# A change to a kernel

A Trainium2 kernel in raw Bass. Each change is traced through the code before it is run; then its result is given, and at the end why.

## The inputs

From the reference program:

~~~python
D_MODEL = 1024
BATCH = 1
SEQ = 256
DEPTH = 1
NSA_WIDTH = D_MODEL // 2
POOL_WIDTH = D_MODEL // 4
SGU_WIDTH = D_MODEL // 4
MIX_WIDTH = NSA_WIDTH + POOL_WIDTH + SGU_WIDTH
NSA_HEADS = 8
NSA_KV_GROUPS = 2
HEADS_PER_GROUP = NSA_HEADS // NSA_KV_GROUPS
HEAD_DIM = NSA_WIDTH // NSA_HEADS
KV_WIDTH = NSA_KV_GROUPS * HEAD_DIM
GATE_WIDTH = NSA_HEADS * 3
CMP_STRIDE = 16
CMP_LEN = 2 * CMP_STRIDE
CMP_HIDDEN = 2 * HEAD_DIM
SEL_BLOCK = 64
SEL_TOPK = 16
N_LOCAL_SEL = 2
SEL_RATIO = SEL_BLOCK // CMP_STRIDE
SEL_AGG = (1.0, 2.0, 2.0, 2.0, 1.0)
FORCE_SCORE = 1e9
WINDOW = 512
Q_BLOCK = 128
REL_BUCKETS = 32
REL_MAX_DIST = 1024
POOL_WINDOWS = (2, 4, 8, 16)
POOL_GROUPS = len(POOL_WINDOWS)
POOL_CH = POOL_WIDTH // POOL_GROUPS
SGU_GROUPS = 4
SGU_CH = SGU_WIDTH // SGU_GROUPS
SGU_CHUNK = 128
IN_WIDTHS = (NSA_WIDTH, KV_WIDTH, KV_WIDTH, KV_WIDTH, KV_WIDTH, KV_WIDTH, KV_WIDTH,
             GATE_WIDTH, POOL_WIDTH, SGU_WIDTH, SGU_WIDTH)
MEM_LEN = 256
def setup_inputs(seed=0):
    out = dict(first_inputs(seed))
    for name, value in second_inputs(seed + 1).items():
        if name != "x":
            out[name + "_2"] = value
    return out
def setup_inputs(seed=0):
    import zlib
    import numpy as np
    out = dict(_drawn_inputs(seed))
    spreads = {}
    factors = {'cmp_b1': 8.0,
     'cmp_b2': 8.0,
     'sgu_norm_b': 8.0,
     'conv_b': 6.864,
     'mlstm_head_norm_w_2': 7.432}
    for name, (base, spread) in spreads.items():
        noise = np.random.default_rng([zlib.crc32(name.encode()), seed]).standard_normal(out[name].shape)
        drawn = base * np.exp(spread * noise) if base else spread * noise
        out[name] = __import__('jax').numpy.asarray(drawn.astype(out[name].dtype))
    for name, factor in factors.items():
        out[name] = (out[name] * factor).astype(out[name].dtype)
    return out
~~~

## The kernel

This version passes the check below. Parts that the changes do not touch are left out, as marked.

~~~python
from contextlib import ExitStack
import concourse.bass as bass
from concourse import mybir
F32 = mybir.dt.float32
F32R = mybir.dt.float32r
ALU = mybir.AluOpType
ACT = mybir.ActivationFunctionType
AX = mybir.AxisListType
P = 128
S = 256
META = 16
T = META + S
D = 1024
KT = D // P
# ... lines 15 to 19 left out
E_TILES = 16
# ... lines 21 to 27 left out
EDGE, PITCH, FRAME = 48, 320, 64
# ... lines 29 to 31 left out
_LAYOUT = [("kc", 1), ("vc", 1), ("vsw", 2), ("ks", 1), ("kw", 1), ("qa", 1), ("cmp", 4), ("qb", 3), ("gates", 1), ("sgu_v", 2), ("sgu_u", 2),
           ("pool", 2), ("mk", 8), ("sgu_mix", 0), ("pool_mix", 0), ("w_out", 8), ("mv", 4), ("mq", 8), ("mv2", 4),
           ("mo", 8), ("up", 44), ("down", 22), ("conv_in", 64), ("conv_out", 16), ("lgates", 1), ("lk", 8),
           ("lq", 8), ("lv", 16), ("oz", 32), ("lout", 16)]
CHUNK = {}
NCHUNKS = 0
for _name, _n in _LAYOUT:
    CHUNK[_name] = NCHUNKS
    NCHUNKS += _n
_TILES = dict(sgu_v=1, cmp=1, vsw=1, sgu_mix=1, pool_mix=2, mv=2, mv2=2, mo=2, down=2, conv_out=8, lout=2, oz=8)
TILE = {}
_t = 0
for _name, _n in _LAYOUT:
    TILE[_name] = _t
# ... lines 46 to 81 left out
        self.eng, self.sem, self.count = eng, sem, 0
# ... lines 83 to 97 left out
def build(nc, weights, x_in, mem_in, meta_in, params, final_gain, rel_bias, onehot, out, bias_rows):
    with ExitStack() as ctx:
        def sb(name, shape, dt=F32):
            return ctx.enter_context(nc.sbuf_tensor(name, shape, dt))
        def sem(name):
            return ctx.enter_context(nc.semaphore(name))
# ... lines 104 to 115 left out
        AH = sb("AH", [P, FRAME + E_TILES * PITCH], F32R)
        AL = sb("AL", [P, FRAME + E_TILES * PITCH], F32R)
# ... lines 118 to 132 left out
        def ar(off, *dims):
            n = 1
            for d in dims:
                n *= d
            v = AR[:, off:off + n]
            if len(dims) == 1:
                return v
            if len(dims) == 2:
                return v.rearrange("p (a b) -> p a b", a=dims[0])
            if len(dims) == 3:
                return v.rearrange("p (a b c) -> p a b c", a=dims[0], b=dims[1])
            return v.rearrange("p (a b c d) -> p a b c d", a=dims[0], b=dims[1], c=dims[2])
# ... lines 145 to 158 left out
        vcmp = ar(7472, GROUPS, HD)
        Sc = ar(7840, 2, HEADS, NCMP)
        gT = ar(8080, S)
        gtok = ar(8336, 2, 24)
# ... lines 163 to 169 stand in the diff
        mv = ar(10508, 2, 2)
        rs2 = ar(10512, 2)
        mx4 = ar(10516, 4)
        sm4 = ar(10520, 4)
# ... lines 174 to 180 left out
        squares = [ar(at, 512) for at in (3072, 4608, 5120, 5632)]
# ... lines 182 to 186 left out
        yv = Y[:, :, :].rearrange("p a b -> p (a b)")
        pT = yv[:, 0:544].rearrange("p (a b) -> p a b", a=2)
        wA = yv[:, 544:1088].rearrange("p (a b) -> p a b", a=2)
        wB = yv[:, 1088:1632].rearrange("p (a b) -> p a b", a=2)
# ... lines 191 to 198 stand in the diff
        Ut = ar(1536, 2, S)
        cT = ar(0, T)
        CX = ar(512, T + 2)
        SZ = ar(1024, T)
# ... lines 203 to 208 left out
        def heads_of(part):
            flat = part[:, :, :].rearrange("p a b -> p (a b)") if len(part.shape) == 3 else part
            return flat[:, 0:LHEADS * V_PITCH].rearrange("p (h c) -> p h c", h=LHEADS)[:, :, 0:L_COLS]
        VHI, VLO = [heads_of(part) for part in (XH, XL)], [heads_of(part) for part in (AH, AL)]
# ... lines 213 to 254 left out
        PTB = psum("turned", 1024)
        OB = [psum("outs0", 512), psum("outs1", 512)]
        def spread(w):
            return OB[0][:, 0:w]
        def spread_mem():
            return PTB[:, 512:512 + S]
# ... lines 261 to 290 left out
            sem("sgu_gelu"), sem("sgu_var"), sem("sgu_root"), sem("sgu_normed"), sem("sgu_mixed"))
        pool_padded, pool_diff, pool_mixed = sem("pool_padded"), sem("pool_diff"), sem("pool_mixed")
        sgu_gated, mix_hi, mix_lo, kc_zero = sem("sgu_gated"), sem("mix_hi"), sem("mix_lo"), sem("kc_zero")
        gate_turned = sem("gate_turned")
        cs_ready, cs_shifted, cs_exp, cp_ready, cp_turned, cp_copied = (
# ... lines 296 to 301 stand in the diff
        c_sig = sem("c_sig")
        g_raw, g_ln, g_rows, g_turned, g_cols = (
            sem("g_raw"), sem("g_ln"), sem("g_rows"), sem("g_turned"), sem("g_cols"))
        g_split, em_ready, l_tails, rows_zero = sem("g_split"), sem("em_ready"), sem("l_tails"), sem("rows_zero")
        l_vturned, l_vhi, l_vcopied = sem("l_vturned"), sem("l_vhi"), sem("l_vcopied")
# ... lines 307 to 318 left out
        def acc(t):
            return ACC[t % 2]
        def wide_acc(name, r, w):
            return acc(TILE[name] + r)[:, 0:w] if r < 2 else SC[:, (r - 2) * 512:(r - 2) * 512 + w]
        def pool_part(r, j):
            rows = slice(r * HD, (r + 1) * HD)
            return rows, acc(TILE["pool_mix"] + r)[rows, j * S:(j + 1) * S]
        def out_acc(m):
            return (SC[:, 0:S], SC[:, 512:512 + S], OB[0][:, 0:S])[m] if m < EARLY else acc(TILE["w_out"] + m)[:, 0:S]
        def turned_rows(k):
            return PTB[:, span(k, S)] if k < 4 else OB[(k - 4) // 2][:, span(k % 2, S)]
# ... lines 330 to 337 left out
        def freed(ins, t):
            ins.then_inc(evacuated[t % 2], 1)
# ... lines 340 to 342 left out
        def tile_cols(k, w):
            at = EDGE + k * (S if w == S else PITCH)
            return slice(at, at + w) if isinstance(k, int) else bass.ds(at, w)
        def a_hi(k, w=S):
            return AH[:, tile_cols(k, w)]
        def a_lo(k, w=S):
            return AL[:, tile_cols(k, w)]
# ... lines 350 to 353 left out
        def l_in(part, lo):
            return lambda k: part[:, EDGE + (8 + k) * PITCH + lo:EDGE + (8 + k) * PITCH + T]
        def l_out(part, e):
            h, v = e // 4, e % 4
            return (VHI if part is AH else VLO)[v // 2][:, h, v % 2 * S:(v % 2 + 1) * S]
        def v_cols(w):
            return slice(w * P, (w + 1) * P) if w < 2 else slice(258 + (w - 2) * P, 258 + (w - 1) * P)
        def num_acc(q, half):
            w = 258 if half == 0 else S
            return OB[half][:, 0:w] if q == 0 else PTB[:, half * 512:half * 512 + w]
# ... lines 364 to 406 left out
        def _(pool):
            chain = Chain(pool, pool_steps)
            def sum_squares(ready, lo):
                ready(0)
                for m in range(1, KT - 1):
                    ready(m)
                    ins = nc.gpsimd.tensor_tensor(SS[:, lo:T], SQ[:, 0, lo:T] if m == 1 else SS[:, lo:T], SQ[:, m, lo:T], ALU.add)
# ... lines 414 to 416 left out
            def rest(pre, lo, h, l):
                for k in range(1, KT, 2):
                    pool.wait_ge(normed_hi, 8 * pre + k + 1)
                    nc.gpsimd.tensor_tensor(l(k), SQ[:, k, lo:T], h(k).bitcast(F32), ALU.subtract).then_inc(rest_pool, 1)
# ... lines 421 to 456 left out
            def ffn_pool(p, i, hidden, rest):
# ... lines 458 to 461 left out
                nc.gpsimd.tensor_tensor(rest, Ft[:, p % 2, :], hidden.bitcast(F32), ALU.subtract).then_inc(act_lo, 1)
# ... lines 463 to 482 left out
            for h in range(LHEADS):
                for at in (S, 2 * S):
                    pool.wait_ge(l_decay, 3 * h + 1 + at // S)
# ... lines 486 to 490 left out
        def _(act):
            chain = Chain(act, act_steps)
            def hi(n, i=0):
# ... lines 494 to 496 left out
                nc.scalar.activation(w_hi[:, n % SLOTS, :], raw[:, n % SLOTS, :], ACT.Copy).then_inc(hi_ready, 1)
            def ahead(n, i=0):
                if n + AHEAD < NCHUNKS:
                    hi(n + AHEAD, i)
            def load_root():
                nc.scalar.activation(small[:, 157:158], eps_col, ACT.Sqrt)
            def take_token_root(e):
                act.wait_ge(stat_ready, e + 1)
                nc.scalar.activation(token_root, OB[1][:, 0:2], ACT.Sqrt, bias=eps_col).then_inc(root_ready, 1)
# ... lines 506 to 510 left out
            def keep_rstd(e, w):
                act.wait_ge(rstd_spread, e + 1)
                nc.scalar.activation(rstd[:, T - w:T], spread(w), ACT.Copy).then_inc(rstd_ready, 1)
            def to_hi(pre, lo, dst, k):
                act.wait_ge(normed, k + 1)
                nc.scalar.activation(dst(k), SQ[:, k, lo:T], ACT.Copy).then_inc(normed_hi, 1)
            def to_hi_and_square(lo, u, gain, fill=None):
                for k in range(0, KT, 2):
                    for j in (k, k + 1):
                        act.wait_ge(x_updated, KT * u + j + 1)
                        nc.scalar.activation(XH[:, j, X_EDGE:X_EDGE + T - lo], XR[:, j, lo:T], ACT.Copy, scale=col(gain, j)).then_inc(raw_hi, 1)
# ... lines 522 to 524 left out
            def to_y(t, m, gain, n, src=None):
# ... lines 526 to 532 left out
                else:
                    wait_chunk(act, n)
                    nc.scalar.activation(Y[:, m, META:T], src, ACT.Copy, scale=col(gain, m)).then_inc(y_ready, 1)
                    freed(nc.scalar.activation(SQ[:, m, META:T], src, ACT.Square), t)
            def rows_norm(name, u, per):
                n, t = CHUNK[name], TILE[name]
                for c in range(2 * per):
                    ahead(n + c)
                    if c == per:
                        wait_chunk(act, n + per - 1)
                        for b in range(2):
                            nc.scalar.activation(sqv[:, span(b, 512)], acc(t + b)[:, :], ACT.Square,
# ... lines 545 to 557 left out
                for part in range(2):
                    last = nc.scalar.activation(y_rows[:, 1, span(part, S)], acc(t + 1)[:, span(part, S)], ACT.Copy,
                                                scale=row_rstd[:, 1:2])
                    if part == 0:
                        last.then_inc(rows_left, 1)
                freed(last, t + 1)
# ... lines 564 to 568 left out
            for k in range(KT):
                if k % 4 == 0:
                    act.wait_ge(x_loaded[k // 4], 16)
                nc.scalar.activation(XH[:, k, X_EDGE:X_EDGE + T - META], XR[:, k, META:T], ACT.Copy, scale=col("g_mix_pre", k)).then_inc(normed_hi, 1)
# ... lines 573 to 582 left out
            nc.scalar.activation(rstd_tok, OB[0][:, S:S + 2], ACT.Copy).then_inc(token_rstd, 1)
            def shift(v, name):
                wait_evacuated(act, TILE[name])
                for g in range(GROUPS):
                    nc.scalar.activation(KC2[HD:P, v, g, 0:S - 1], KC2[0:HD, v, g, 1:S], ACT.Copy).then_inc(shifted, 1)
# ... lines 588 to 591 left out
            nc.scalar.activation(AH[:, 2048:3072], RF[:, :, :, :, :].rearrange("p a b c d -> p (a b c d)"), ACT.Copy).then_inc(rf_hi, 1)
# ... lines 593 to 596 left out
            nc.scalar.activation(vec[0:HEADS, :], PTB[0:HEADS, 512:1024], ACT.Copy).then_inc(bias_copied, 1)
            hi(9)
            def swap(j, name):
                wait_evacuated(act, TILE[name])
                for a, b in ((0, HD), (HD, 0)):
                    nc.scalar.activation(kS[a:a + HD, j, :], kT[b:b + HD, j, :], ACT.Copy).then_inc(swapped, 1)
            hi(10)
            take_root(NORM_MEM, S, loaded=True, stat=PTB)
# ... lines 605 to 612 left out
            nc.scalar.activation(rstd_m[:, 0:S], spread_mem(), ACT.Copy).then_inc(mem_rstd, 1)
            act.wait_ge(cmp_hidden, 1)
            nc.scalar.activation(hk, OB[1][:, 0:32], ACT.Gelu_apprx_tanh, bias=col("cmp_b1", 0)).then_inc(cmp_copied, 1)
            act.wait_ge(hc_zero, 1)
            for r in range(4):
                nc.scalar.activation(hc[:, :, r, 0:NCMP], OB[0][:, 0:32].rearrange("p (g c) -> p g c", g=2)[:, :, 0:NCMP],
# ... lines 619 to 627 left out
            def out_hi(j):
                act.wait_ge(outs, j + 1)
                nc.scalar.activation(a_hi(j), OB[j % 2][:, 0:S], ACT.Copy).then_inc(act_hi, 1)
            def fill_act(h):
                if h == 0:
                    t = TILE["sgu_v"]
                    wait_chunk(act, CHUNK["sgu_v"] + 1)
                    for b in range(2):
                        last = nc.scalar.activation(vg[:, b, :], acc(t)[:, b * S:(b + 1) * S], ACT.Copy, scale=rstd_tok[:, b:b + 1])
                        if b == 0:
                            chain.note(last)
                    freed(last, t)
                    act.wait_ge(cp_turned, 1)
                    nc.scalar.activation(PcT[:, :, :], OB[0][:, 0:512].rearrange("p (g t) -> p g t", g=2),
                                         ACT.Copy).then_inc(cp_copied, 1)
# ... lines 643 to 646 left out
                if h == 2:
                    act.wait_ge(sgu_var, 1)
                    nc.scalar.activation(rs2, mv[:, :, 1], ACT.Sqrt, bias=eps_col).then_inc(sgu_root, 1)
            def keep_mem_keys(c):
                n, t = CHUNK["mk"] + c, TILE["mk"] + c
                wait_chunk(act, n)
                freed(nc.scalar.activation(KTm[:, c, :], acc(t)[:, 0:S], ACT.Copy), t)
            for h in range(HEADS):
# ... lines 655 to 677 left out
                if h == 0:
                    act.wait_ge(mem_normed, 1)
                    nc.scalar.activation(MH[:, :, :], mem_raw, ACT.Copy).then_inc(mem_hi, 1)
# ... lines 681 to 683 left out
                nc.scalar.activation(PTx[:, :, :], PTB[:, :].rearrange("p (b t) -> p b t", b=2)[:, :, 0:384],
                                     ACT.Copy).then_inc(copied, 1)
# ... lines 686 to 689 left out
            for j in range(2):
                nc.scalar.activation(a_hi(6 + j), vg[:, j, :], ACT.Copy).then_inc(mix_hi, 1)
            act.wait_ge(pool_mixed, 1)
            for r in range(2):
                for j in range(2):
                    rows, mixed = pool_part(r, j)
                    nc.scalar.activation(a_hi(4 + j)[rows], mixed, ACT.Copy, scale=col("pool_scale", j)[rows]).then_inc(mix_hi, 1)
            out_hi(3)
            for m in range(KT):
                n, t = CHUNK["w_out"] + m, TILE["w_out"] + m
                ahead(n)
                to_y(t, m, "g_mix_post", n, out_acc(m))
            def v_act(name, q):
# ... lines 703 to 710 stand in the diff
                if q == 1:
                    ahead(CHUNK["mv"] + 1)
                if q == 2:
                    v_act("mv", 0)
            to_hi_and_square(META, 0, "g_mem_pre", mv_fill)
            ahead(CHUNK["mv"] + 2)
            take_root(NORM_X1, S, loaded=True)
            v_act("mv", 1)
            ahead(CHUNK["mv"] + 3)
# ... lines 720 to 728 left out
                    if b < 1:
                        chain.link(last)
                last.then_inc(m_exped, 1)
            def m_copy(h):
# ... lines 733 to 739 stand in the diff
                nc.scalar.activation(AH[:, EDGE + 2 * h * S:EDGE + (2 * h + 2) * S], OB[h % 2][:, :], ACT.Copy).then_inc(act_hi, 1)
            for m in range(KT):
                ahead(CHUNK["mq"] + m)
                if m in (4, 5):
# ... lines 744 to 749 left out
            ahead(CHUNK["mv2"])
            m_exp(3)
            v_act("mv2", 0)
            m_hi(1)
            ahead(CHUNK["mv2"] + 1)
            ahead(CHUNK["mv2"] + 2)
            m_copy(2)
            v_act("mv2", 1)
            ahead(CHUNK["mv2"] + 3)
# ... lines 759 to 785 left out
            def ffn_hidden(p, i, dst):
                act.wait_ge(act_ready, p + 1 + 2 * i)
                nc.scalar.activation(dst, Ft[:, p % 2, :], ACT.Copy).then_inc(act_hi, 1)
# ... lines 789 to 808 left out
            def conv_act(i, order=range(4)):
# ... lines 810 to 818 left out
                nc.scalar.activation(a_hi(i, T), Fc, ACT.Copy).then_inc(act_hi, 1)
# ... lines 820 to 823 left out
            for m in range(KT):
# ... lines 825 to 828 left out
                nc.scalar.activation(XH[:, m, X_EDGE:X_EDGE + T], XR[:, m, :], ACT.Copy, scale=col("g_mlstm", m)).then_inc(raw_hi, 1)
# ... lines 830 to 834 left out
            for m in range(KT):
                ahead(CHUNK["lk"] + m)
                to_hi(PRE_H1, 0, l_in(AH, 0), m)
            for m in range(KT):
# ... lines 839 to 846 left out
                if m == 2:
                    wait_evacuated(act, TILE["lk"] + KT - 2)
                    wait_evacuated(act, TILE["lk"] + KT - 1)
                    for a in range(0, TAIL_ROWS, STRIP):
                        nc.scalar.activation(lk_tail[:, :, a:a + STRIP].rearrange("p m (q c) -> p m q c", q=2),
                                             lk[:, :, META:T].rearrange("p m (q c) -> p m q c", q=2)[:, :, :, TAIL],
                                             ACT.Copy).then_inc(l_tails, 1)
# ... lines 854 to 865 left out
            def probs_hi(h):
# ... lines 867 to 869 left out
                nc.scalar.activation(PH_tail, pair(PF[0:TAIL_ROWS, L_TAIL]), ACT.Copy).then_inc(l_phi, 1)
                nc.scalar.activation(PH[:, S:L_PARTS], PF[:, S:L_PARTS], ACT.Copy).then_inc(l_phi, 1)
            def v_hi(m):
                act.wait_ge(l_vturned, m + 1)
                o, c = OB[m % 2], v_cols(m % 4)
                for b in range(2):
                    nc.scalar.activation(VHI[b][:, m // 4, c], o[:, b * P:(b + 1) * P], ACT.Copy).then_inc(l_vhi, 1)
                nc.scalar.activation(v_tail(m // 4)[:, c], o[0:TAIL_ROWS, 2 * P:3 * P], ACT.Copy).then_inc(l_vhi, 1)
            for m in range(E_TILES):
# ... lines 879 to 883 left out
                chain.note(nc.scalar.activation(lvT[:, m % 2, 0:TAIL_ROWS].rearrange("p (a q c) -> p a q c", q=2, c=META),
                                                tails(acc(t)[:, META:T]).unsqueeze(1).to_broadcast([P, TAIL_ROWS // STRIP, 2, META]), ACT.Copy))
                last = nc.scalar.activation(lvT[:, m % 2, TAIL_ROWS:TAIL_ROWS + S], acc(t)[:, 0:S], ACT.Copy)
                chain.wait()
                freed(last, t)
# ... lines 889 to 896 left out
            def z_sigmoid(h):
# ... lines 898 to 900 left out
                for q in range(2):
                    nc.scalar.activation(tz[:, q, :], OB[q][:, :], ACT.Sigmoid).then_inc(z_sig, 1)
# ... lines 903 to 954 left out
            for b in range(2):
# ... lines 956 to 960 left out
                nc.scalar.activation(final[:, b, 0:512], scaled[:, b, :], ACT.Copy, scale=small[:, 48 + b:49 + b]).then_inc(final_ready[b], 1)
        @block.tensor
        def _(pe):
# ... lines 964 to 1151 left out
            nc.tensor.matmul(PTB[0:HEADS, 512:1024], rb[:, :], hot[0:33, :], start=True, stop=True).then_inc(bias_vec, 1)
# ... lines 1153 to 1174 left out
            nc.tensor.transpose(OB[1][:, 0:32], ch[0:32, 0:P], ident[0:32, 0:32])
            nc.tensor.transpose(OB[0][:, 0:32], ch[32:64, P:S], ident[32:64, 32:64]).then_inc(cmp_hidden, 1)
# ... lines 1177 to 1179 left out
            for g in range(GROUPS):
                for half in range(2):
                    nc.tensor.matmul(OB[0][half * HD:(half + 1) * HD, g * 16:g * 16 + NCMP], w2[:, 0:HD], hk[:, g * 16:g * 16 + NCMP],
                                     start=True, stop=True)
            for g in range(GROUPS):
                last = nc.tensor.matmul(OB[0][:, 64 + g * HD:64 + (g + 1) * HD], hc[:, g, :, :].rearrange("p a b -> p (a b)"),
# ... lines 1186 to 1191 left out
            for j in range(4):
                wait_evacuated(pe, query(j)[1])
                for b in range(2):
                    o = (b * 4 + j) * 32
                    last = nc.tensor.matmul(PTB[:, o:o + 32], qT[:, j, b * P:(b + 1) * P], kcmp[:, j // 2, :, :].rearrange("p h c -> p (h c)"),
# ... lines 1197 to 1199 left out
            for b in range(2):
                last = nc.tensor.transpose(OB[1][:, b * 24:(b + 1) * 24], gT[0:24, b * P:(b + 1) * P], ident[0:24, 0:24])
            last.then_inc(gate_turned, 1)
            def sgu_products():
# ... lines 1204 to 1209 left out
                for h in range(4):
                    for b in range(2):
                        o = acc(t)[(h % 2) * HD:(h % 2 + 1) * HD, (h // 2) * S + b * P:(h // 2) * S + (b + 1) * P]
                        last = nc.tensor.matmul(o, vn[:, b, h * HD:(h + 1) * HD], sw[:, h, :], start=True, stop=True)
                last.then_inc(sgu_mixed, 1)
            def pool_products():
                pe.wait_ge(pool_diff, 1)
                pw = col("pool_w", 0, 128).rearrange("p (a b) -> p a b", a=2)
                for r in range(2):
                    t = TILE["pool_mix"] + r
                    pe.wait_ge(evacuated[t % 2], t // 2)
                    for j in range(2):
                        last = nc.tensor.matmul(acc(t)[r * HD:(r + 1) * HD, j * S:(j + 1) * S], pw[r * HD:(r + 1) * HD, j, :],
# ... lines 1223 to 1241 left out
            def turn(h):
# ... lines 1243 to 1247 left out
                for c in range(2):
                    o = c * 512
                    nc.tensor.transpose(PTB[:, o:o + P], Sx[:, c * P:(c + 1) * P], ident[:, :])
                    nc.tensor.transpose(PTB[:, o + P:o + S], Sx[:, S + c * S:S + c * S + P], ident[:, :])
                    last = nc.tensor.transpose(PTB[:, o + S:o + S + P], Sx[:, S + c * S + P:S + (c + 1) * S], ident[:, :])
                last.then_inc(turned, 1)
            def pv(h):
# ... lines 1255 to 1261 left out
                o = [OB[j % 2][c * HD:(c + 1) * HD, 0:S] for c in range(2)]
# ... lines 1263 to 1275 left out
            for h in range(HEADS):
# ... lines 1277 to 1279 left out
                elif h < HEADS - 1:
                    name, c = (("sgu_u", 0), ("pool", 0), ("mk", 0), ("mk", 2), ("mk", 4), ("mk", 6))[h - 1]
                    x = (mem_h, mem_l) if name == "mk" else (xh, xl)
                    if h == 1:
                        pe.wait_ge(cp_ready, 1)
                        pe.wait_ge(cmp_kv, 2)
                        for g in range(GROUPS):
                            for b in range(2):
                                last = nc.tensor.transpose(OB[0][:, g * S + b * P:g * S + (b + 1) * P],
# ... lines 1289 to 1325 left out
            for q in range(2):
                pair_tokens(CHUNK["mv"] + 2 * q, TILE["mv"] + q, mem_h, mem_l, (lambda: spread_tokens(NORM_MIX)) if q == 0 else None)
# ... lines 1328 to 1335 left out
                    for j in range(2):
                        last = nc.tensor.matmul(SC[:, (h % 2) * 512 + b * S:(h % 2) * 512 + (b + 1) * S],
                                                qM[:, 2 * h + j, b * P:(b + 1) * P], KTm[:, 2 * h + j, :],
                                                start=(j == 0), stop=(j == 1))
                last.then_inc(m_scores, 1)
# ... lines 1341 to 1362 stand in the diff
                chunk(CHUNK["mq"] + m, TILE["mq"] + m, xh, xl, S, ready=raw_ready(RAW_X1) if m == 0 else None)
                if m == 0:
                    spread_rstd(NORM_X1, S)
                if m == 2:
                    m_qk(0)
# ... lines 1368 to 1377 left out
            pair_tokens(CHUNK["mv2"], TILE["mv2"], mem_h, mem_l)
            m_pv(1)
            m_turn(2)
            pair_tokens(CHUNK["mv2"] + 2, TILE["mv2"] + 1, mem_h, mem_l)
# ... lines 1382 to 1390 left out
            keep_warm(1, PTB)
# ... lines 1392 to 1411 left out
            for m in range(KT):
                chunk(CHUNK["lq"] + m, TILE["lq"] + m, l_in(AH, META), l_in(AL, META), S, ready=h1_ready if m == 0 else None)
                if m == 6:
                    pe.wait_ge(g_rows, 4)
                    pe.wait_ge(rows_zero, 3)
                    for b in range(2):
                        nc.tensor.transpose(OB[0][:, span(b, P)], gA[:, span(b, P)], ident[:, :])
                    for b in range(2):
                        nc.tensor.transpose(OB[0][:, span(2 + b, P)], rstd_m[:, META + b * P:META + (b + 1) * P], ident[:, :])
                    last = nc.tensor.transpose(OB[1][0:TAIL_ROWS, 0:P], gA_tail, ident[:, :])
# ... lines 1422 to 1467 left out
            def v_turn(m):
# ... lines 1469 to 1473 left out
                o = OB[m % 2]
# ... lines 1475 to 1477 left out
            for m in range(E_TILES):
                chunk(CHUNK["lv"] + m, TILE["lv"] + m, l_in(AH, 0), l_in(AL, 0), T)
# ... lines 1480 to 1483 left out
            def rows_chunk(n, c, o, t=None):
                pe.wait_ge(lo_ready, n + 1)
                x = l_in(AH, META), l_in(AL, META)
# ... lines 1487 to 1492 left out
            for h in range(LHEADS):
                n, t = CHUNK["oz"] + 8 * h, TILE["oz"] + 2 * h
                o = [acc(t)[:, :], acc(t + 1)[:, :]]
# ... lines 1496 to 1508 left out
                for c in range(4):
                    rows_chunk(n + 4 + c, c, [OB[0][:, :], OB[1][:, :]])
            x = (lambda k: l_out(AH, k)), (lambda k: l_out(AL, k))
            t = TILE["lout"]
            for half in range(2):
                o = [acc(t + b)[:, :] if half == 0 else SC[:, span(b, 512)] for b in range(2)]
# ... lines 1515 to 1537 left out
        def _(dve):
            chain = Chain(dve, vec_steps)
            V = nc.vector
            def lo(n, i=0):
                dve.wait_ge(hi_ready, n + 1 + 4 * i)
                s = n % SLOTS
                V.tensor_tensor(w_lo[:, s, :], raw[:, s, :], w_hi[:, s, :].bitcast(F32), ALU.subtract).then_inc(lo_ready, 1)
            def ahead(n, i=0):
                if n + AHEAD < NCHUNKS:
                    lo(n + AHEAD, i)
# ... lines 1548 to 1552 left out
            def apply_norm(pre, gain, a, r, h, l, k):
# ... lines 1554 to 1557 left out
                if k >= 0 and (pre == PRE_X or k % 2 == 0):
                    dve.wait_ge(normed_hi, 8 * pre + k + 1)
                    V.tensor_tensor(l(k), SQ[:, k, a:T], h(k).bitcast(F32), ALU.subtract).then_inc(normed_lo, 1)
            def raw_rest(u, gain, a, k):
                dve.wait_ge(raw_hi, 8 * u + k + 1)
                V.scalar_tensor_tensor(out=XL[:, k, X_EDGE:X_EDGE + T - a], in0=XR[:, k, a:T], scalar=col(gain, k),
                                       in1=XH[:, k, X_EDGE:X_EDGE + T - a].bitcast(F32), op0=ALU.mult, op1=ALU.subtract).then_inc(raw_lo, 1)
# ... lines 1565 to 1627 left out
            for k in range(KT):
                dve.wait_ge(normed_hi, k + 1)
                V.scalar_tensor_tensor(out=XL[:, k, X_EDGE:X_EDGE + T - META], in0=XR[:, k, META:T], scalar=col("g_mix_pre", k),
                                       in1=XH[:, k, X_EDGE:X_EDGE + T - META].bitcast(F32), op0=ALU.mult, op1=ALU.subtract).then_inc(normed_lo, 1)
# ... lines 1632 to 1666 left out
            V.tensor_tensor(AL[:, 2048:3072], rf, AH[:, 2048:3072].bitcast(F32), ALU.subtract).then_inc(cmp_in, 1)
# ... lines 1668 to 1711 left out
            for g in range(GROUPS):
                rows = slice(g * HD, (g + 1) * HD)
                chain.note(V.tensor_scalar(kcmp[rows, :, g, 0:NCMP], OB[0][rows, 0:32].rearrange("p (g c) -> p g c", g=2)[:, :, 0:NCMP],
                                           col("cmp_b2k")[rows], None, ALU.add))
            for g in range(GROUPS):
                chain.note(V.tensor_tensor(vcmp[:, g, :], OB[0][:, 64 + g * HD:64 + (g + 1) * HD], col("cmp_b2v", 0, 64), ALU.add))
# ... lines 1718 to 1730 left out
            freed(V.tensor_tensor(gT[0:24, :], acc(t)[0:24, 0:S], rstd[0:24, META:T], ALU.mult), t)
# ... lines 1732 to 1734 left out
            chain.link(V.tensor_scalar(gtok[:, :, :], OB[1][:, 0:48].rearrange("p (a b) -> p a b", a=2), 1.0, None, ALU.add))
            chain.link(V.reciprocal(gtok[:, :, :], gtok[:, :, :]))
            sc = Sc[:, :, :, :].rearrange("p b h c -> p (b h) c")
            def compressed_scores():
# ... lines 1739 to 1741 left out
                for b in range(2):
                    blocks = CMP_FIRST + b * (P // CSTRIDE)
                    chain.note(V.tensor_tensor(Sc[:, b, :, 0:blocks], PTB[:, b * P:(b + 1) * P].rearrange("p (h c) -> p h c", h=HEADS)[:, :, 0:blocks],
# ... lines 1745 to 1748 left out
                V.tensor_tensor(sc, sc, m16.unsqueeze(2).to_broadcast([P, 16, NCMP]), ALU.subtract).then_inc(cs_shifted, 1)
# ... lines 1750 to 1764 left out
            def out_lo(j):
                dve.wait_ge(act_hi, j + 1)
                V.tensor_tensor(a_lo(j), OB[j % 2][:, 0:S], a_hi(j).bitcast(F32), ALU.subtract).then_inc(act_lo, 1)
            sbias = col("sgu_bias", 0, 256).rearrange("p (a b) -> p a b", a=2)
            inv = col("pool_inv", 0, 512).rearrange("p (a b) -> p a b", a=2)
            def fill_dve(h):
                if h == 1:
# ... lines 1772 to 1775 left out
                    for b in range(2):
                        last = V.bn_aggr(mv[:, b, :], stats[:, b, :])
# ... lines 1778 to 1780 left out
                if h == 2:
                    dve.wait_ge(sgu_root, 1)
                    chain.link(V.reciprocal(rs2, rs2))
                    for b in range(2):
                        chain.note(V.tensor_scalar(vn[:, b, :], vg[:, b, :], mv[:, b, 0:1], rs2[:, b:b + 1], ALU.subtract, ALU.mult))
# ... lines 1786 to 1799 left out
                if h == 6:
# ... lines 1801 to 1803 left out
                    V.tensor_tensor(pd, pd, pT[:, :, META:T], ALU.subtract).then_inc(pool_diff, 1)
            def fill_late(h):
                if h == 1:
                    for j in range(2):
                        n, t = CHUNK["sgu_u"] + j, TILE["sgu_u"] + j
                        wait_chunk(dve, n)
                        freed(V.tensor_tensor(uT[:, j, :], acc(t)[:, 0:S], rstd[:, META:T], ALU.mult), t)
                    dve.wait_ge(mem_hi, 1)
                    V.tensor_tensor(ML[:, :, :], mem_raw, MH[:, :, :].bitcast(F32), ALU.subtract).then_inc(mem_lo, 1)
                if h == 2:
                    for j in range(2):
# ... lines 1815 to 1818 left out
                        freed(V.tensor_tensor(pT[:, j, META:T], acc(t)[:, 0:S], rstd[:, META:T], ALU.mult), t)
                if h == HEADS - 1:
                    t = TILE["sgu_mix"]
                    dve.wait_ge(sgu_mixed, 1)
                    freed(V.tensor_tensor(vg[:, :, :].rearrange("p j (n t) -> p j n t", n=2),
                                          acc(t)[:, :].rearrange("p (j n t) -> p j n t", j=2, n=2),
# ... lines 1825 to 1867 left out
            for j in range(2):
                dve.wait_ge(mix_hi, 1 + j)
                V.tensor_tensor(a_lo(6 + j), vg[:, j, :], a_hi(6 + j).bitcast(F32), ALU.subtract).then_inc(mix_lo, 1)
            for r in range(2):
                dve.wait_ge(mix_hi, 4 + 2 * r)
                for j in range(2):
                    rows, mixed = pool_part(r, j)
                    last = V.scalar_tensor_tensor(out=a_lo(4 + j)[rows], in0=mixed, scalar=col("pool_scale", j)[rows],
                                                  in1=a_hi(4 + j)[rows].bitcast(F32), op0=ALU.mult, op1=ALU.subtract)
                freed(last, TILE["pool_mix"] + r)
            out_lo(3)
            for m in range(KT):
                ahead(CHUNK["w_out"] + m)
            post_norm(NORM_MIX, 0, "g_mem_pre", META, lambda: ahead(CHUNK["mv"]), lambda: ahead(CHUNK["mv"] + 1))
            ahead(CHUNK["mv"] + 2)
# ... lines 1883 to 1888 stand in the diff
                                AX.X, ALU.max, negate=True).then_inc(m_max, 1)
            def m_normalise(h):
                dve.wait_ge(m_exped, h + 1)
                chain.link(V.reciprocal(small[:, 32 + 2 * h:34 + 2 * h], small[:, 24 + 2 * h:26 + 2 * h]))
                for b in range(2):
                    last = V.tensor_scalar(Em[:, h % 2, b, :], Em[:, h % 2, b, :], small[:, 32 + 2 * h + b:33 + 2 * h + b], None, ALU.mult)
                    if b == 0:
                        chain.link(last)
                last.then_inc(m_probs, 1)
            def m_lo(h):
# ... lines 1899 to 1904 stand in the diff
                freed(V.scalar_tensor_tensor(out=qM[:, m, :], in0=acc(t)[:, 0:S], scalar=(D // MEM_HEADS) ** -0.5, in1=rstd[:, META:T],
                                             op0=ALU.mult, op1=ALU.mult), t)
                ahead(n)
                if m in (3, 5):
# ... lines 1909 to 1923 stand in the diff
            rows_update("mo", 0, 1, "g_mem_post", "g_ffn_pre", META)
            ahead(CHUNK["up"])
            invert_root(NORM_X2, S)
            ahead(CHUNK["up"] + 1)
# ... lines 1928 to 1930 left out
            def ffn_dve(p, i, first=False, second=False, third=False):
                for v in range(2):
# ... lines 1933 to 1936 left out
                    freed(V.tensor_tensor(Ut[:, v, :], up_acc((2 * p + v) % 4), rstd[:, META:T], ALU.mult), t)
# ... lines 1938 to 1976 left out
            def conv_dve(i, first=False, second=False):
                n, t = CHUNK["conv_in"], TILE["conv_in"]
                wait_chunk(dve, n, i)
                freed(V.tensor_tensor(cT, conv_acc(0), rstd2, ALU.mult), t)
# ... lines 1981 to 1984 left out
                freed(V.tensor_tensor(CX[:, 2:T + 2], conv_acc(1), cT, ALU.mult), t + 1)
# ... lines 1986 to 1995 left out
                freed(V.tensor_tensor(ZZ, conv_acc(2), rstd[:, :], ALU.mult), t + 2)
# ... lines 1997 to 2002 left out
                freed(V.tensor_tensor(Fc, conv_acc(3), Yc, ALU.mult), t + 3)
# ... lines 2004 to 2006 left out
                V.tensor_tensor(a_lo(i, T), Fc, a_hi(i, T).bitcast(F32), ALU.subtract).then_inc(act_lo, 1)
# ... lines 2008 to 2015 left out
            for m in range(KT):
# ... lines 2017 to 2019 left out
                freed(V.tensor_tensor(XR[:, m, :], acc(t)[:, 0:T], XR[:, m, :], ALU.add), t)
# ... lines 2021 to 2024 left out
            def lk_tiles(first, end):
                for m in range(first, end):
                    n, t = CHUNK["lk"] + m, TILE["lk"] + m
                    wait_chunk(dve, n)
                    freed(V.tensor_tensor(lk[:, m, :], acc(t)[:, 0:T], rstd[:, :], ALU.mult), t)
                    apply_norm(PRE_H1, "g_mlstm", 0, rstd[:, :], l_in(AH, 0), l_in(AL, 0), m + 1)
# ... lines 2031 to 2033 left out
            freed(V.tensor_tensor(gx[0:36, :], acc(t)[0:36, 0:T], rstd[0:36, :], ALU.mult), t)
            ahead(n)
            apply_norm(PRE_H1, "g_mlstm", 0, rstd[:, :], l_in(AH, 0), l_in(AL, 0), 0)
            lk_tiles(0, KT)
            for m in range(KT):
                n, t = CHUNK["lq"] + m, TILE["lq"] + m
                wait_chunk(dve, n)
                freed(V.tensor_scalar(lq[:, m, :], acc(t)[:, 0:S], S ** -0.5, None, ALU.mult), t)
# ... lines 2042 to 2046 left out
                if m == 2:
# ... lines 2048 to 2052 left out
                    chain.link(V.tensor_tensor(lf[0:LHEADS, :], lf[32:36, :], gl[32:36, :], ALU.subtract))
                if m == 3:
                    chain.link(V.tensor_tensor_scan(gF[0:LHEADS, :], gone[0:LHEADS, :], lf[0:LHEADS, :], 0.0, ALU.mult, ALU.add))
                    dve.wait_ge(rows_zero, 3)
                    V.tensor_tensor(gA[0:LHEADS, :], gx[0:LHEADS, :], gF[0:LHEADS, :], ALU.subtract).then_inc(g_rows, 1)
                    dve.wait_ge(g_rows, 1)
                    chain.link(V.tensor_tensor_scan(gM[0:LHEADS, :], gone[0:LHEADS, :], gA[0:LHEADS, :], 0.0, ALU.mult, ALU.max))
                if m == 4:
# ... lines 2061 to 2064 left out
                    V.tensor_tensor(negFM, negM, gF[0:LHEADS, :], ALU.subtract).then_inc(g_rows, 1)
                    chain.link(V.tensor_copy(rows_hl[0:LHEADS, :], negM[:, META:T]))
                    V.tensor_tensor(rows_hl[STRIP:STRIP + LHEADS, :], negM[:, META:T], rows_hl[0:LHEADS, :].bitcast(F32),
                                    ALU.subtract).then_inc(g_split, 1)
                if m == 7:
                    dve.wait_ge(g_turned, 1)
                    chain.note(V.tensor_copy(acol[0:TAIL_ROWS, 2, :], OB[1][0:TAIL_ROWS, 0:LHEADS]))
                    turned_gates = OB[0][:, :].rearrange("p (a b) -> p a b", a=4)[:, :, 0:LHEADS]
# ... lines 2073 to 2086 left out
            def probs_lo(h):
                dve.wait_ge(l_phi, 2 * h + 2)
                lows = slice(2 * STRIP, TAIL_ROWS)
                V.tensor_tensor(PL, PF[:, S:L_PARTS], PH[:, S:L_PARTS].bitcast(F32), ALU.subtract).then_inc(l_probs, 1)
                V.tensor_tensor(PH_tail[lows], pair(PF[lows, L_TAIL]), PH_tail[lows].bitcast(F32), ALU.subtract).then_inc(l_probs, 1)
# ... lines 2092 to 2121 left out
            def gate_z(h):
                for q in range(2):
                    dve.wait_ge(z_sig, 2 * h + q + 1)
                    V.tensor_tensor(tz[:, q, :], OB[q][:, :], tz[:, q, :], ALU.mult).then_inc(z_freed, 1)
# ... lines 2126 to 2128 left out
            def l_lo(h):
                for v in range(4):
                    e = 4 * h + v
                    dve.wait_ge(act_hi, base_hi + 4 * h + 2 * (v // 2) + 2)
                    V.scalar_tensor_tensor(out=l_out(AL, e), in0=SC[:, v * S:(v + 1) * S], scalar=col("head_norm", e),
                                           in1=l_out(AH, e).bitcast(F32), op0=ALU.mult, op1=ALU.subtract).then_inc(act_lo, 1)
# ... lines 2135 to 2208 left out
def _pack_weights(np, a):
    ar = np.arange
# ... lines 2211 to 2234 left out
    mv = lin(a["w_mv"][0])
# ... lines 2236 to 2243 left out
        for part in (1, 2, 3, 0):
# ... lines 2245 to 2322 left out
~~~

## The check

Each version is built for the chip and then run in the instruction-level simulator with its race detector on. The run must end, and the outputs must be finite and agree with the reference within bounds. A version can fail by a data race, a semaphore race, a deadlock, NaN or inf, wrong values, a read of memory that it has not written, or a refusal by the build. The simulator fills memory that was never written with NaN and refuses most reads of bytes that still belong to an earlier tile.

## Change 1, to the kernel above

~~~diff
--- before.py
+++ after.py
@@ -163,7 +163,6 @@
         m16 = ar(8384, 16)
         s16 = ar(8400, 16)
         KTm = ar(8448, KT, S)
-        VM = ar(0, KT, 2, P)
         hot = ar(0, 512)
         vec = ar(512, 512)
         stats = ar(10496, 2, 6)
@@ -191,8 +190,12 @@
         pd = yv[:, 1632:2144].rearrange("p (a b) -> p a b", a=2)
         mem_raw = yv[:, 0:2048].rearrange("p (a b) -> p a b", a=KT)
         qM = ar(4608, KT, S)
+        def upper(part, at, *dims):
+            v = part[:, 2112 + at:2112 + at + dims[0] * dims[1] * dims[2]]
+            return v.rearrange("p (a b c) -> p a b c", a=dims[0], b=dims[1])
+        VH, VL = upper(AH, 0, KT, 2, P), upper(AL, 0, KT, 2, P)
+        PTH, PTL = upper(AH, 2048, 2, 2, S), upper(AL, 2048, 2, 2, S)
         Em = ar(2048, 2, 2, S)
-        PTm = ar(3072, 2, 2, S)
         Gt = ar(0, 2, S)
         Vt = ar(512, 2, S)
         Ft = ar(1024, 2, S)
@@ -296,6 +299,7 @@
             sem("cs_ready"), sem("cs_shifted"), sem("cs_exp"), sem("cp_ready"), sem("cp_turned"), sem("cp_copied"))
         scores, max_ready, exped, probs, turned, copied, outs = (
             sem("scores"), sem("max_ready"), sem("exped"), sem("probs"), sem("turned"), sem("copied"), sem("outs"))
+        m_vh, m_pl = sem("m_vh"), sem("m_pl")
         m_scores, m_max, m_exped, m_probs, m_turned, m_copied, m_outs = (
             sem("m_scores"), sem("m_max"), sem("m_exped"), sem("m_probs"), sem("m_turned"), sem("m_copied"), sem("m_outs"))
         f_init, f_gelu = sem("f_init"), sem("f_gelu")
@@ -703,8 +707,8 @@
                 n, t = CHUNK[name] + 2 * q, TILE[name] + q
                 wait_chunk(act, n + 1)
                 h = q + (2 if name == "mv2" else 0)
-                freed(nc.scalar.activation(VM[:, 2 * h:2 * h + 2, :, :].rearrange("p r b c -> p b r c"),
-                                           acc(t)[:, :].rearrange("p (b r c) -> p b r c", b=2, r=2), ACT.Copy), t)
+                nc.scalar.activation(VH[:, 2 * h:2 * h + 2, :, :].rearrange("p r b c -> p b r c"),
+                                     acc(t)[:, :].rearrange("p (b r c) -> p b r c", b=2, r=2), ACT.Copy).then_inc(m_vh, 1)
             take_token_root(NORM_MIX)
             ahead(CHUNK["mv"])
             def mv_fill(q):
@@ -733,7 +737,7 @@
                 act.wait_ge(m_turned, h + 1)
                 if h >= 2:
                     act.wait_ge(m_outs, h - 1)
-                nc.scalar.activation(PTm[:, h % 2, :, :], PTB[:, (h % 2) * 512:(h % 2) * 512 + 512].rearrange("p (m t) -> p m t", m=2),
+                nc.scalar.activation(PTH[:, h % 2, :, :], PTB[:, (h % 2) * 512:(h % 2) * 512 + 512].rearrange("p (m t) -> p m t", m=2),
                                      ACT.Copy).then_inc(m_copied, 1)
             def m_hi(h):
                 act.wait_ge(m_outs, h + 1)
@@ -1341,22 +1345,25 @@
             def m_turn(h):
                 pe.wait_ge(m_probs, h + 1)
                 if h >= 2:
-                    pe.wait_ge(m_copied, h - 1)
+                    pe.wait_ge(m_pl, h - 1)
                 for m in range(2):
                     for b in range(2):
                         last = nc.tensor.transpose(PTB[:, (h % 2) * 512 + m * S + b * P:(h % 2) * 512 + m * S + (b + 1) * P],
                                                    Em[:, h % 2, b, m * P:(m + 1) * P], ident[:, :])
                 last.then_inc(m_turned, 1)
             def m_pv(h):
-                pe.wait_ge(m_copied, h + 1)
+                pe.wait_ge(m_pl, h + 1)
                 t = TILE[("mv", "mv2")[h // 2]] + h % 2
                 wait_evacuated(pe, t)
                 if h >= 2:
                     pe.wait_ge(act_lo, ACT_MEM + h - 1)
                 for v in range(2):
+                    o = OB[h % 2][:, v * S:(v + 1) * S]
                     for m in range(2):
-                        last = nc.tensor.matmul(OB[h % 2][:, v * S:(v + 1) * S], VM[:, 2 * h + v, m, :], PTm[:, h % 2, m, :],
-                                                start=(m == 0), stop=(m == 1))
+                        vh, vl = VH[:, 2 * h + v, m, :], VL[:, 2 * h + v, m, :]
+                        nc.tensor.matmul(o, vh, PTH[:, h % 2, m, :], start=(m == 0), stop=False)
+                        nc.tensor.matmul(o, vh, PTL[:, h % 2, m, :], start=False, stop=False)
+                        last = nc.tensor.matmul(o, vl, PTH[:, h % 2, m, :], start=False, stop=(m == 1))
                 last.then_inc(m_outs, 1)
             stat_x(NORM_X1, 1, S)
             for m in range(KT):
@@ -1883,6 +1890,18 @@
             invert_root(NORM_X1, S)
             ahead(CHUNK["mv"] + 3)
             wait_rstd(dve, NORM_X1)
+            def values_rest(h):
+                t = TILE[("mv", "mv2")[h // 2]] + h % 2
+                dve.wait_ge(m_vh, h + 1)
+                freed(V.tensor_tensor(VL[:, 2 * h:2 * h + 2, :, :].rearrange("p r b c -> p b r c"),
+                                      acc(t)[:, :].rearrange("p (b r c) -> p b r c", b=2, r=2),
+                                      VH[:, 2 * h:2 * h + 2, :, :].rearrange("p r b c -> p b r c").bitcast(F32), ALU.subtract), t)
+            def probs_rest(h):
+                dve.wait_ge(m_copied, h + 1)
+                if h >= 2:
+                    dve.wait_ge(m_outs, h - 1)
+                V.tensor_tensor(PTL[:, h % 2, :, :], PTB[:, (h % 2) * 512:(h % 2) * 512 + 512].rearrange("p (m t) -> p m t", m=2),
+                                PTH[:, h % 2, :, :].bitcast(F32), ALU.subtract).then_inc(m_pl, 1)
             def m_maximum(h):
                 dve.wait_ge(m_scores, h + 1)
                 V.tensor_reduce(small[:, 16 + 2 * h:18 + 2 * h], SC[:, (h % 2) * 512:(h % 2) * 512 + 512].rearrange("p (b m) -> p b m", b=2),
@@ -1899,6 +1918,8 @@
                 dve.wait_ge(act_hi, ACT_MEM + h + 1)
                 V.tensor_tensor(AL[:, EDGE + 2 * h * S:EDGE + (2 * h + 2) * S], OB[h % 2][:, :], AH[:, EDGE + 2 * h * S:EDGE + (2 * h + 2) * S].bitcast(F32),
                                 ALU.subtract).then_inc(act_lo, 1)
+            values_rest(0)
+            values_rest(1)
             for m in range(KT):
                 n, t = CHUNK["mq"] + m, TILE["mq"] + m
                 wait_chunk(dve, n)
@@ -1909,15 +1930,23 @@
                     m_maximum((m - 3) // 2)
                 if m in (4, 6):
                     m_normalise((m - 4) // 2)
+                if m == 6:
+                    probs_rest(0)
             m_maximum(2)
             m_normalise(2)
             m_lo(0)
+            probs_rest(1)
             ahead(CHUNK["mv2"])
             m_maximum(3)
             m_normalise(3)
+            values_rest(2)
             m_lo(1)
-            for c in range(1, 4):
-                ahead(CHUNK["mv2"] + c)
+            ahead(CHUNK["mv2"] + 1)
+            ahead(CHUNK["mv2"] + 2)
+            probs_rest(2)
+            values_rest(3)
+            ahead(CHUNK["mv2"] + 3)
+            probs_rest(3)
             m_lo(2)
             m_lo(3)
             rows_ahead("mo", 0, 4)
~~~

### Trace

1. Hunks in order.
   - `VM` at AR 0..2047 is removed.
   - `PTm` is removed. `VH`, `VL`, `PTH`, `PTL` are added as views of `AH`/`AL` from column 2112.
   - Semaphores `m_vh` and `m_pl` are added.
   - ACT `v_act` writes `VH` and increments `m_vh`. Its `freed` on `evacuated[t % 2]` is gone.
   - ACT `m_copy` writes `PTH`.
   - PE `m_turn` and `m_pv` wait on `m_pl`. `m_pv` does three matmuls per `m` into `OB[h % 2]`.
   - DVE gains `values_rest` (writes `VL`, now carries `freed`) and `probs_rest` (writes `PTL`, increments `m_pl`).
   - `values_rest(0)` and `values_rest(1)` go before the `mq` loop.
   - The remaining calls are interleaved in and after that loop.

2. Space and overlap. `AH` is `FRAME + E_TILES * PITCH` = 64 + 16·320 = 5184 columns. `VH` takes 2112..4159 (8·2·128 = 2048). `PTH` takes 4160..5183 (2·2·256 = 1024), which ends exactly at the edge. The memory results use `EDGE + 2 * h * S`; for h = 3 this is 1584..2095, below 2112. The mixer's `a_hi(7)` ends at 48 + 8·256 = 2096. The old `AH[:, 2048:3072]` contents belong to the compression stage, long before. There is no overlap.

3. Operands. ACT and DVE may both read PSUM. `V.tensor_tensor` in `values_rest` has one PSUM input and one SBUF input, within the PSUM page's limit of one PSUM tensor input for VectorE. The matmul operands are all F32R, the output is 256 columns, and `start` is set only at `m == 0` on the first of the six matmuls. Six products form hi·hi + hi·lo + lo·hi. The accumulation is sound: for v = 1, the start clears bits of the bank after v = 0 has finished.

4. Does DVE read the accumulator bank while ACT reads it? `dve.wait_ge(m_vh, h + 1)` follows ACT's increment attached to the copy, so the two reads are ordered. `probs_rest` waits `m_copied` h + 1 in the same way. PTB halves are 512 fp32 each, one bank, so `m_copy(1)` and `probs_rest(0)` touch different banks. That closes.

5. Is `PTH`/`PTL` reuse ordered? For h = 2, `m_copy` waits `m_outs` 1 and `probs_rest` waits `m_outs` 1. `m_pv(0)` produced that increment after `m_pl` 1, so both the DVE read and the PE reads are complete. `m_turn(2)` overwrites PTB bank 0 only after `m_pl` 1, hence after `probs_rest(0)` read it. That closes.

6. Who frees the `mv` accumulators, and when? Before the change, ACT freed tile mv+0 in `v_act("mv", 0)`, called from `mv_fill` at `q == 2`, and tile mv+1 in `v_act("mv", 1)` after `take_root(NORM_X1, ...)`. Neither depended on the spread rstd of NORM_X1. Now the only `freed` for these tiles is in `values_rest`, on the DVE queue.

7. What precedes `values_rest(0)` on DVE? The lines are `invert_root(NORM_X1, S)`, `ahead(CHUNK["mv"] + 3)`, `wait_rstd(dve, NORM_X1)`, three function definitions, then `values_rest(0)`, `values_rest(1)`, and the loop. So the new evacuation stands after the wait for rstd. The queue is in order (the PSUM page of the Trainium skill states strict FIFO for VectorE), and a wait on it holds everything behind.

8. What does that wait need? `rstd` is written by ACT in `keep_rstd`: `act.wait_ge(rstd_spread, e + 1)`, then an activation from `spread(w)` (OB[0]) with `.then_inc(rstd_ready, 1)`. The body of `wait_rstd` is left out. Its name, and the reads of `rstd[:, META:T]` straight after it in the loop, make it the wait for this write; no other printed line orders the first of those reads.

9. Where does PE issue the spread? In the `mq` loop: `chunk(CHUNK["mq"] + m, TILE["mq"] + m, ...)` first, then `if m == 0: spread_rstd(NORM_X1, S)`. So the spread of NORM_X1 comes after the whole of chunk mq+0 in PE's program.

10. What does chunk mq+0 need? `_TILES` gives `mv=2`, so TILE["mq"] = TILE["mv"] + 2 and both mq+0 and mv+0 use `ACC[t % 2]`, the same bank. The body of `chunk` is left out. The printed protocol for an accumulator is in `pool_products`: `pe.wait_ge(evacuated[t % 2], t // 2)`. With t = TILE["mv"] + 2 the required count is TILE["mv"]//2 + 1, which includes the evacuation of tile mv+0. Without that wait, mq+0 would overwrite values not yet read.

11. Joining steps 7 to 10:
    - PE at chunk mq+0 waits for `evacuated` of mv+0.
    - That increment is on DVE's `values_rest(0)`.
    - DVE is held at `wait_rstd(dve, NORM_X1)`.
    - That needs ACT's `keep_rstd`, which needs `rstd_spread`.
    - `rstd_spread` comes from PE's `spread_rstd(NORM_X1, S)`, behind chunk mq+0.

    Could another increment satisfy `evacuated`? `freed` for mq tiles comes later on DVE, and ACT's `v_act` no longer increments. The count stays one short. The ring has no exit.

12. The remaining schedule, briefly. `values_rest(2)` needs `m_vh` 3 from `v_act("mv2", 0)`, after PE's `pair_tokens(CHUNK["mv2"], ...)`. `m_pv(1)` needs `m_pl` 2 from `probs_rest(1)`, issued before it. `m_lo(0)` needs `m_pv(0)`, whose `m_pl` 1 comes from `probs_rest(0)` at m = 6. ACT's `m_copy(0)` and `m_copy(1)` lie in left-out lines, so their places cannot be checked; the rest is consistent.

13. Weighing. The PSUM and `AH` sharing is ordered, and the arithmetic is finite. The ring of step 11 lies on fixed program orders of three queues, so it holds on every schedule and is met before the first `mq` product. It rests on unprinted bodies, `chunk` and `wait_rstd` among them, each of these two pinned by what the passing kernel must do for correctness. The forecast is a hang at the start of the `mq` loop.

Verdict before the run: it deadlocks (chance of passing: 5 in 100).

### Result

The version deadlocked.

~~~text
DeadlockException: Deadlock detected!
simulate(): machine quiescent with 6 timeline(s) still parked — deadlock:
  Core 0: ACT waits for PE, PE waits for ACT.
  The program has branches, so an instruction said to be still to come may never run.
  Core 0: ACT is stuck at I-705 (Activation, kernel.py:517): rstd_spread (Sem137) is 3 and must be >= 4. PE I-3349 (Matmult, kernel.py:979) would add 1, but comes 28 instructions after I-3313, where PE is stuck; 3 more instructions would add to it.
  Core 0: PE is stuck at I-3313 (EventSemaphore, just before kernel.py:1058): evacuated1 (Sem130) is 17 and must be >= 18. ACT I-1458 (Activation, kernel.py:890) would add 1, but comes 414 instructions after I-705, where ACT is stuck; 48 more instructions would add to it.
  Core 0: DVE is stuck at I-7471 (EventSemaphore, just before kernel.py:1896): rstd_ready (Sem153) is 1 and must be >= 2. ACT I-705 (Activation, kernel.py:517) would add 1, but ACT is stuck at it; 3 more instructions would add to it.
  Core 0: SP is stuck at I-8845 (FusedRegOps, just before kernel.py:378): lo_ready (Sem127) is 44 and must be >= 45. DVE I-7478 (TensorTensor, kernel.py:1551) would add 1, but comes 4 instructions after I-7471, where DVE is stuck; 167 more instructions would add to it.
  Core 0: PL is stuck at I-8847 (FusedRegOps, just before kernel.py:464): f_gelu (Sem204) is 0 and must be >= 1. ACT I-870 (Activation, kernel.py:789) would add 1, but comes 105 instructions after I-705, where ACT is stuck; 9 more instructions would add to it.
~~~

## Trying a fix

Step 11 found this ring: PE lacks `evacuated1` 18 (has 17), DVE lacks `rstd_ready` 2 (has 1), and ACT lacks `rstd_spread` 4 (has 3). A repair must let DVE run `values_rest(0)` and `values_rest(1)` before `wait_rstd(dve, NORM_X1)`.

~~~diff
--- before.py
+++ after.py
@@ -1890,5 +1890,4 @@
             invert_root(NORM_X1, S)
             ahead(CHUNK["mv"] + 3)
-            wait_rstd(dve, NORM_X1)
             def values_rest(h):
                 t = TILE[("mv", "mv2")[h // 2]] + h % 2
@@ -1921,4 +1920,5 @@
             values_rest(0)
             values_rest(1)
+            wait_rstd(dve, NORM_X1)
             for m in range(KT):
                 n, t = CHUNK["mq"] + m, TILE["mq"] + m
~~~

Both `v_act` calls for `mv` stand before the NORM_X1 spread is needed, so `m_vh` reaches 2 and both accumulators are freed. `invert_root` and `ahead(CHUNK["mv"] + 3)` keep their places. The rstd wait still precedes every `mq` read, and no count changes. A left-out order of `m_copy`, `m_turn` and `m_pv`, or an unprinted user of `AH`/`AL` above column 2112, could still hide a second fault, though passing is likelier. Chance of passing: 76 in 100.

The patched version passed the check.

The run confirms that the moved wait ends the ring; the patched version was not run on a chip. The patch cures the fault and gives up no part of the change. "A repair must" is false for `values_rest(1)`: PE issues `spread_rstd(NORM_X1, S)` before chunk mq+1, so by the printed order moving `values_rest(0)` alone would break this ring. It is also too strong for `values_rest(0)`: if PE issued `spread_rstd(NORM_X1, S)` before chunk mq+0, this ring would be broken with the DVE order unchanged. No run tested either.

## Why change 1 failed

The rule comes from the code: an evacuation must not sit behind a wait whose signal depends on work that PE issues after its own wait for that evacuation. Before the change ACT's `v_act("mv", 0)` freed the bank inside `to_hi_and_square`, ahead of any use of the new rstd. A chip would likely hang too (not run), since the ring lies in the kernel's own waits and queue orders.

The trace in hindsight. Steps 6 to 11 decided it. The result settles the doubt about the left-out bodies of `chunk` and `wait_rstd`: PE waits for `evacuated1` to reach 18, which agrees with the step 10 formula (35 // 2 + 1 = 18), and DVE waits for `rstd_ready`, as step 8 inferred.

Step 7 is false in "three function definitions": five stand between the wait and `values_rest(0)`, namely `values_rest`, `probs_rest`, `m_maximum`, `m_normalise` and `m_lo`.

Step 2 is false in "There is no overlap": `AH[:, 2048:3072]` shares columns 2112 to 3071 with `VH`, so only time separates them. The patched version passed the race detector with that sharing in place.

Step 6's "Neither depended" rests on left-out lines of `take_root` for tile mv+1. Step 12 rests on left-out calls of `m_copy`; the patched version ran to its end with them.

To carry over. When a change moves the release of an accumulator bank to another engine's queue, list the waits ahead of the new release, and check whether any needs a signal that the matmul engine issues only after its own wait for that bank.
